# Strassen-form down projection, with one more plain up-projection pair and split operand sums

A Trainium2 kernel in Tile, reviewed for correctness before it was run.

## The reference

~~~python
import math
import jax, jax.numpy as jnp
from jax import lax
import numpy as np
D_MODEL = 1024
BATCH = 1
SEQ = 1024
DEPTH = 1
MEM_LEN = 256
MIX_WIDTH = D_MODEL
GDN_HEADS = 4
GDN_HEAD_DIM = 128
GDN_WIDTH = GDN_HEADS * GDN_HEAD_DIM
CFM_WIDTH = MIX_WIDTH - GDN_WIDTH
GDN_SHORT_CONV = 4
CHUNK = 64
CFM_KERNEL = 31
XATTN_HEADS = 4
XATTN_HEAD_DIM = D_MODEL // XATTN_HEADS
D_FF = 2816
FFN_CONV = 3
EPS = 1e-6
IN_COLS = 4 * GDN_WIDTH + 2 * GDN_HEADS + 2 * CFM_WIDTH
kernel_name = "hybrid_gdn_conformer_xattn_convffn"
def rmsnorm(x, g):
    xf = x.astype(jnp.float32)
    y = xf * lax.rsqrt(jnp.mean(xf * xf, axis=-1, keepdims=True) + EPS)
    return (y * g.astype(jnp.float32)).astype(x.dtype)
def layernorm(x, g, b):
    xf = x.astype(jnp.float32)
    mu = jnp.mean(xf, axis=-1, keepdims=True)
    xc = xf - mu
    var = jnp.mean(xc * xc, axis=-1, keepdims=True)
    return (xc * lax.rsqrt(var + EPS) * g.astype(jnp.float32) + b.astype(jnp.float32)).astype(x.dtype)
def l2norm(x):
    return x * lax.rsqrt(jnp.sum(x * x, axis=-1, keepdims=True) + EPS)
def causal_dwconv(x, w):
    K, C = w.shape
    return lax.conv_general_dilated(
        x, w[:, None, :].astype(x.dtype), window_strides=(1,), padding=[(K - 1, 0)],
        dimension_numbers=("NWC", "WIO", "NWC"), feature_group_count=C)
def gated_delta_rule_chunked(q, k, v, g, beta):
    B, T, H, Dk = q.shape
    Dv = v.shape[-1]
    N = T // CHUNK
    def to_chunks(a):
        a = a.reshape((B, N, CHUNK, H) + a.shape[3:])
        return jnp.moveaxis(a, (1, 3), (0, 2))
    qc = to_chunks(q * (Dk ** -0.5))
    kc = to_chunks(k)
    vc = to_chunks(v)
    bc = to_chunks(beta)
    gc = jnp.cumsum(to_chunks(g), axis=-1)
    idx = jnp.arange(CHUNK)
    causal = idx[:, None] >= idx[None, :]
    strict = idx[:, None] > idx[None, :]
    diff = gc[..., :, None] - gc[..., None, :]
    decay = jnp.where(causal, jnp.exp(jnp.where(causal, diff, 0.0)), 0.0)
    kb = kc * bc[..., None]
    L = jnp.where(strict, jnp.einsum('nbhid,nbhjd->nbhij', kb, kc) * decay, 0.0)
    eye = jnp.eye(CHUNK, dtype=jnp.float32)
    rhs = jnp.concatenate([vc * bc[..., None], kb * jnp.exp(gc)[..., None]], axis=-1)
    sol = lax.linalg.triangular_solve(eye + L, rhs, left_side=True, lower=True, unit_diagonal=True)
    u = sol[..., :Dv]
    w = sol[..., Dv:]
    attn_intra = jnp.einsum('nbhid,nbhjd->nbhij', qc, kc) * decay
    def step(S, inp):
        q_i, k_i, u_i, w_i, g_i, a_i = inp
        v_new = u_i - jnp.einsum('bhcd,bhde->bhce', w_i, S)
        o = (jnp.einsum('bhcd,bhde->bhce', q_i * jnp.exp(g_i)[..., None], S)
             + jnp.einsum('bhij,bhje->bhie', a_i, v_new))
        g_last = g_i[..., -1]
        k_dec = k_i * jnp.exp(g_last[..., None] - g_i)[..., None]
        S = S * jnp.exp(g_last)[..., None, None] + jnp.einsum('bhcd,bhce->bhde', k_dec, v_new)
        return S, o
    S0 = jnp.zeros((B, H, Dk, Dv), jnp.float32)
    _, o = lax.scan(step, S0, (qc, kc, u, w, gc, attn_intra))
    return jnp.moveaxis(o, (0, 2), (1, 3)).reshape(B, T, H, Dv)
def hybrid_mixer(h, w_in, gdn_conv_w, a_log, dt_bias, gdn_norm_g,
                 cfm_dw_w, cfm_dw_b, cfm_ln_g, cfm_ln_b, w_out):
    B, T, _ = h.shape
    z = h @ w_in
    s1 = 3 * GDN_WIDTH
    s2 = 4 * GDN_WIDTH
    s3 = s2 + GDN_HEADS
    s4 = s3 + GDN_HEADS
    qkv, gate, a_logit, b_logit, cfm_in = jnp.split(z, [s1, s2, s3, s4], axis=-1)
    qkv = jax.nn.silu(causal_dwconv(qkv, gdn_conv_w)).astype(jnp.float32)
    q, k, v = jnp.split(qkv, 3, axis=-1)
    shp = (B, T, GDN_HEADS, GDN_HEAD_DIM)
    q = l2norm(q.reshape(shp))
    k = l2norm(k.reshape(shp))
    v = v.reshape(shp)
    g = -jnp.exp(a_log.astype(jnp.float32)) * jax.nn.softplus(
        a_logit.astype(jnp.float32) + dt_bias.astype(jnp.float32))
    beta = jax.nn.sigmoid(b_logit.astype(jnp.float32))
    o = gated_delta_rule_chunked(q, k, v, g, beta)
    o = rmsnorm(o, gdn_norm_g) * jax.nn.silu(gate.astype(jnp.float32).reshape(shp))
    o_gdn = o.reshape(B, T, GDN_WIDTH).astype(h.dtype)
    c = jax.nn.glu(cfm_in, axis=-1)
    c = causal_dwconv(c, cfm_dw_w) + cfm_dw_b
    c = jax.nn.silu(layernorm(c, cfm_ln_g, cfm_ln_b))
    return jnp.concatenate([o_gdn, c], axis=-1) @ w_out
def memory_cross_attention(h, mem_n, w_q, w_kv, w_o):
    B, T, _ = h.shape
    M = mem_n.shape[1]
    q = (h @ w_q).reshape(B, T, XATTN_HEADS, XATTN_HEAD_DIM)
    k, v = jnp.split(mem_n @ w_kv, 2, axis=-1)
    k = k.reshape(B, M, XATTN_HEADS, XATTN_HEAD_DIM)
    v = v.reshape(B, M, XATTN_HEADS, XATTN_HEAD_DIM)
    s = jnp.einsum('bthd,bmhd->bhtm', q, k).astype(jnp.float32) * (XATTN_HEAD_DIM ** -0.5)
    p = jax.nn.softmax(s, axis=-1).astype(h.dtype)
    o = jnp.einsum('bhtm,bmhd->bthd', p, v).reshape(B, T, D_MODEL)
    return o @ w_o
def conv_glu_ffn(h, w_up, conv_w, conv_b, w_down):
    u = causal_dwconv(h @ w_up, conv_w) + conv_b
    a, b = jnp.split(u, 2, axis=-1)
    return (jax.nn.silu(a) * b) @ w_down
def setup_inputs(seed: int = 0) -> dict:
    key = jax.random.key(seed)
    ks = jax.random.split(key, 24)
    f32 = jnp.float32
    def nrm(k, shape, scale):
        return jax.random.normal(k, shape, f32) * scale
    x = nrm(ks[0], (BATCH, SEQ, D_MODEL), 1.0)
    mem = nrm(ks[1], (BATCH, MEM_LEN, D_MODEL), 1.0)
    norm_g = 1.0 + nrm(ks[2], (DEPTH, 6, D_MODEL), 0.05)
    w_in = nrm(ks[3], (DEPTH, D_MODEL, IN_COLS), D_MODEL ** -0.5)
    gdn_conv_w = nrm(ks[4], (DEPTH, GDN_SHORT_CONV, 3 * GDN_WIDTH), GDN_SHORT_CONV ** -0.5)
    gdn_a_log = jnp.log(jax.random.uniform(ks[5], (DEPTH, GDN_HEADS), f32, 1.0, 16.0))
    dt = jnp.exp(jax.random.uniform(ks[6], (DEPTH, GDN_HEADS), f32,
                                    math.log(1e-3), math.log(1e-1)))
    gdn_dt_bias = dt + jnp.log(-jnp.expm1(-dt))
    gdn_norm_g = 1.0 + nrm(ks[7], (DEPTH, GDN_HEAD_DIM), 0.05)
    cfm_dw_w = nrm(ks[8], (DEPTH, CFM_KERNEL, CFM_WIDTH), CFM_KERNEL ** -0.5)
    cfm_dw_b = nrm(ks[9], (DEPTH, CFM_WIDTH), 0.02)
    cfm_ln_g = 1.0 + nrm(ks[10], (DEPTH, CFM_WIDTH), 0.05)
    cfm_ln_b = nrm(ks[11], (DEPTH, CFM_WIDTH), 0.02)
    w_out = nrm(ks[12], (DEPTH, MIX_WIDTH, D_MODEL), MIX_WIDTH ** -0.5)
    mem_norm_g = 1.0 + nrm(ks[13], (DEPTH, D_MODEL), 0.05)
    xa_w_q = nrm(ks[14], (DEPTH, D_MODEL, D_MODEL), D_MODEL ** -0.5)
    xa_w_kv = nrm(ks[15], (DEPTH, D_MODEL, 2 * D_MODEL), D_MODEL ** -0.5)
    xa_w_o = nrm(ks[16], (DEPTH, D_MODEL, D_MODEL), D_MODEL ** -0.5)
    ffn_w_up = nrm(ks[17], (DEPTH, D_MODEL, 2 * D_FF), D_MODEL ** -0.5)
    ffn_conv_w = nrm(ks[18], (DEPTH, FFN_CONV, 2 * D_FF), FFN_CONV ** -0.5)
    ffn_conv_b = nrm(ks[19], (DEPTH, 2 * D_FF), 0.02)
    ffn_w_down = nrm(ks[20], (DEPTH, D_FF, D_MODEL), D_FF ** -0.5)
    return {"x": x, "mem": mem, "norm_g": norm_g, "w_in": w_in, "gdn_conv_w": gdn_conv_w,
            "gdn_a_log": gdn_a_log, "gdn_dt_bias": gdn_dt_bias, "gdn_norm_g": gdn_norm_g,
            "cfm_dw_w": cfm_dw_w, "cfm_dw_b": cfm_dw_b, "cfm_ln_g": cfm_ln_g, "cfm_ln_b": cfm_ln_b,
            "w_out": w_out, "mem_norm_g": mem_norm_g, "xa_w_q": xa_w_q, "xa_w_kv": xa_w_kv,
            "xa_w_o": xa_w_o, "ffn_w_up": ffn_w_up, "ffn_conv_w": ffn_conv_w,
            "ffn_conv_b": ffn_conv_b, "ffn_w_down": ffn_w_down}
def reference(x, mem, norm_g, w_in, gdn_conv_w, gdn_a_log, gdn_dt_bias, gdn_norm_g,
              cfm_dw_w, cfm_dw_b, cfm_ln_g, cfm_ln_b, w_out, mem_norm_g,
              xa_w_q, xa_w_kv, xa_w_o, ffn_w_up, ffn_conv_w, ffn_conv_b, ffn_w_down):
    h = x
    for l in range(DEPTH):
        g = norm_g[l]
        y = hybrid_mixer(rmsnorm(h, g[0]), w_in[l], gdn_conv_w[l], gdn_a_log[l], gdn_dt_bias[l],
                         gdn_norm_g[l], cfm_dw_w[l], cfm_dw_b[l], cfm_ln_g[l], cfm_ln_b[l], w_out[l])
        h = h + rmsnorm(y, g[1])
        y = memory_cross_attention(rmsnorm(h, g[2]), rmsnorm(mem, mem_norm_g[l]),
                                   xa_w_q[l], xa_w_kv[l], xa_w_o[l])
        h = h + rmsnorm(y, g[3])
        y = conv_glu_ffn(rmsnorm(h, g[4]), ffn_w_up[l], ffn_conv_w[l], ffn_conv_b[l], ffn_w_down[l])
        h = h + rmsnorm(y, g[5])
    return h
_drawn_inputs = setup_inputs
def setup_inputs(seed=0):
    import zlib
    import numpy as np
    out = dict(_drawn_inputs(seed))
    spreads = {}
    factors = {'cfm_ln_b': 4.841, 'ffn_conv_b': 4.067}
    for name, (base, spread) in spreads.items():
        noise = np.random.default_rng([zlib.crc32(name.encode()), seed]).standard_normal(out[name].shape)
        drawn = base * np.exp(spread * noise) if base else spread * noise
        out[name] = __import__('jax').numpy.asarray(drawn.astype(out[name].dtype))
    for name, factor in factors.items():
        out[name] = (out[name] * factor).astype(out[name].dtype)
    return out
~~~

## The kernel before

This version passed the check below.

Parts that the change does not touch are left out, as marked.

~~~python
from contextlib import ExitStack
import concourse.bass as bass
import concourse.tile as tile
from concourse import mybir
from concourse._compat import with_exitstack
F32 = mybir.dt.float32
F32R = mybir.dt.float32r
I32 = mybir.dt.int32
AF = mybir.ActivationFunctionType
ALU = mybir.AluOpType
AX = mybir.AxisListType
PSUM = bass.MemoryType.PSUM
DRAM = bass.MemoryType.DRAM
P = 128
T = 1024
D = 1024
KT = 8
M = 256
H = 4
NC = 8
NFF = 22
EPS = 1e-6
O_CONV = 0
O_DW = O_CONV + 12 * 4
O_DB = O_DW + 4 * 31
O_LG = O_DB + 4
O_LB = O_LG + 4
O_FW = O_LB + 4
O_FB = O_FW + 44 * 3
O_GN = O_FB + 44
O_G2 = O_GN + 1
O_GM = O_G2 + 8
O_AL = O_GM + 8
O_DT = O_AL + 4
NPAR = O_DT + 4
C_ID = 0
C_TRI = 128
C_MASK = 256
B = 32
BS = B * P + B
TAP_LAG = 1000
START = "m0 x0 kv0 x1 kv1 x2 kv2 x3 x4 kv3 x5 kv4 x6 x7 kv5 b0 a0 b1 a1 kv6 kv7"
JOIN = ("W0 K0 W1 W2 W3 G0 G1 M0 M1 G2 G3 M2 M3 K1 W4 A0 A1 W5 J0 W6 A2 D0 D1 "
        "G4 G5 M4 M5 G6 G7 M6 M7 T0 T1 T2 T3 W7 J1 D2 D3 A3 S0 T4 T5 T6 T7")
SCAN = ("K8 K9 L0 K10 K11 B0 S1 K12 K13 L1 K14 K15 B1 S2 V0 L2 V1 B2 S3 F3 L3 V2 B3 S4 O3 "
        "W0 S5 V3 P0 S6 W2 S7 W4 F7")
def order(text):
    names = [e.rstrip("0123456789") for e in text.split()]
    return [(n, int(e[len(n):])) for n, e in zip(names, text.split())]
PLAIN = 2
@with_exitstack
def hybrid_layer(
    ctx: ExitStack,
    tc: tile.TileContext,
    x, memt, gains, params, cst, w_in, w_ab, w_kv, w_qt, w_o, w_out, w_up, w_down, out,
):
    nc = tc.nc
    act, dve, pe, sync = nc.scalar, nc.vector, nc.tensor, nc.sync
    def pool(name, bufs=1, side=None, space=None):
        kw = {} if space is DRAM else {"reuse_waits": "tile"}
        if side is not None:
            kw["side"] = side
        if space is not None:
            kw["space"] = space
        return tc.tile_pool(name=name, bufs=bufs, **kw)
    dram = ctx.enter_context(pool("dram", space=DRAM))
    kv_d = dram.tile([P, 8, M], F32, name="kv_d")
    attn_d = dram.tile([H, P, NC, P], F32, name="attn_d")
    mt_d = dram.tile([H, P, NC, P], F32, name="mt_d")
    a_d = dram.tile([KT, P, D], F32, name="a_d")
    vw_d = dram.tile([KT, P, D], F32, name="vw_d")
    gate_d = dram.tile([P, H, T], F32, name="gate_d")
    mix_d = dram.tile([P, H, T], F32, name="mix_d")
    cv_d = dram.tile([P, 4, T], F32, name="cv_d")
    c_d = dram.tile([P, 4, T], F32, name="c_d")
    gc_d = dram.tile([NC * H, P], F32, name="gc_d")
    u_d = dram.tile([H * NC * 4, BS], F32, name="u_d")
    x_d = dram.tile([H * NC * 4, BS], F32, name="x_d")
    h1_d = dram.tile([NC, P, D], F32, name="h1_d")
    h2_d = dram.tile([NC, P, D], F32, name="h2_d")
    mid_d = dram.tile([NFF, P, T], F32, name="mid_d")
    const = ctx.enter_context(pool("const"))
    wpool = ctx.enter_context(pool("wpool"))
    par = const.tile([P, NPAR], F32, name="par")
    ident = const.tile([P, P], F32, name="ident")
    eps = const.tile([P, 1], F32, name="eps")
    nc.gpsimd.memset(eps, EPS)
    psum_es = [ExitStack()]
    psum_pool = [None]
    def set_psum(**tags):
        psum_es[0].close()
        psum_es[0] = ExitStack()
        psum_pool[0] = (psum_es[0].enter_context(pool("ps", space=PSUM)), tags)
    def psum(tag, name):
        p, tags = psum_pool[0]
        return p.tile([P, 512], F32, tag=tag, name=name, bufs=tags[tag])
    def small(n, name, bufs=2, dtype=F32):
        return const.tile([P, n], dtype, tag=f"sm_{name}", name=name, bufs=bufs)
    def row_gain(i, pool):
        g = pool.tile([P, D], F32, tag="gb", name=f"gb{i}", bufs=1)
        sync.dma_start(out=g, in_=gains[i:i + 1, :].to_broadcast([P, D]))
        return g
    def split(w, raw, gain=None):
        if gain is None:
            act.activation(w[:, 0], raw, AF.Copy)
            dve.tensor_tensor(w[:, 1], raw, w[:, 0], op=ALU.subtract)
        else:
            act.activation(w[:, 0], raw, AF.Identity, scale=gain)
            dve.scalar_tensor_tensor(out=w[:, 1], in0=raw, scalar=gain, in1=w[:, 0],
                                     op0=ALU.mult, op1=ALU.subtract)
    def raw_tile(shape, name):
        return wpool.tile(list(shape), F32, tag="raw", name=f"raw_{name}", bufs=2)
    W, W2, WX = range(3)
    wpools = {W: (wpool, "w", 4)}
    specs, spec_at, w_ready = [], {}, {}
    def plan(name, src, gain=None, where=W):
        spec_at[name] = len(specs)
        specs.append((name, src, gain, where))
    w_next = [0]
    def weight(name, ahead=2):
        last = spec_at[name] + ahead
        while w_next[0] <= min(last, len(specs) - 1):
            nm, src, gain, where = specs[w_next[0]]
            if where not in wpools:
                break
            raw = raw_tile((P, D), nm)
            sync.dma_start(out=raw, in_=src)
            wp, tag, bufs = wpools[where]
            w = wp.tile([P, 2, D], F32R, tag=tag, name=f"w_{nm}", bufs=bufs)
            split(w, raw, gain)
            w_ready[nm] = w
            w_next[0] += 1
        return w_ready[name]
    cfm = lambda i: [("b", i), ("a", i)]
    qkv = lambda h: [("k", h), ("q", h), ("v", h)]
    in_order = (cfm(1) + qkv(0) + cfm(2) + qkv(1) + cfm(3)
                + [("k", 2), ("k", 3), ("q", 2), ("q", 3), ("v", 2), ("v", 3)] + [("g", i) for i in range(4)])
    col = {"q": 0, "k": 4, "v": 8, "g": 12, "a": 16, "b": 20}
    for kind, i in order(START):
        if kind == "kv":
            plan(f"kv{i}", w_kv[i])
        elif kind in "ab" and i == 0:
            plan(f"in{col[kind]}", w_in[col[kind]])
    for kind, i in in_order:
        j = col[kind] + i
        plan(f"in{j}", w_in[j])
    for k in range(KT):
        plan(f"q{k}", w_qt[k], where=(W, W2)[k // 2 % 2])
    for j in range(8, 16):
        plan(f"kv{j}", w_kv[j], where=W2)
    for k in range(KT):
        plan(f"o{k}", w_o[k], where=(W, W2)[k % 2])
    for k in range(KT):
        plan(f"wo{k}", w_out[k], where=(W, W, W, W, W2, WX, WX, WX)[k])
    for k in range(KT):
        plan(f"wa{k}", a_d[k], gain=par[:, O_G2 + k:O_G2 + k + 1], where=(WX, W)[k // 4])
    for k in range(KT):
        plan(f"wv{k}", vw_d[k], where=(WX, W)[k // 4])
    for j in (0, NFF, 1, 1 + NFF):
        plan(f"up{j}", w_up[j])
    def rsqrt(a, n, name):
        y = small(n, f"{name}_y", dtype=I32)
        u = small(n, f"{name}_u")
        dve.tensor_scalar(y, a.bitcast(I32), 1, None, op0=ALU.logical_shift_right)
        dve.tensor_scalar(y, y, -1.0, float(0x5F3759DF), op0=ALU.mult, op1=ALU.add)
        yf = y.bitcast(F32)
        for _ in range(3):
            dve.scalar_tensor_tensor(out=u, in0=yf, scalar=-0.5, in1=yf, op0=ALU.mult, op1=ALU.mult)
            dve.tensor_tensor(u, u, a, op=ALU.mult)
            dve.scalar_tensor_tensor(out=yf, in0=u, scalar=1.5, in1=yf, op0=ALU.add, op1=ALU.mult)
        return yf
    def sqrt_r(ssq, n, name, d=D):
        a = small(n, f"{name}_a")
        y = small(n, f"{name}_y")
        u = small(n, f"{name}_u")
        act.activation(y, ssq, AF.Sqrt, scale=1.0 / d, bias=eps)
        dve.tensor_scalar(a, ssq, -0.5 / d, -0.5 * EPS, op0=ALU.mult, op1=ALU.add)
        dve.reciprocal(y, y)
# ... lines 179 to 181 left out
    def rms_r(ssq, n, name, d=D):
        a = small(n, f"{name}_a")
        dve.tensor_scalar(a, ssq, 1.0 / d, EPS, op0=ALU.mult, op1=ALU.add)
        return rsqrt(a, n, name)
    def transpose_split(src, hi, lo, name):
        for q in range(2):
            tp = psum("g", f"tp_{name}_{q}")
# ... lines 189 to 191 left out
            v = tp.rearrange("p (k t) -> p k t", k=4)
            act.activation(hi(q), v, AF.Copy)
            dve.tensor_tensor(lo(q), v, hi(q), op=ALU.subtract)
    def mm3(o, wh, wl, xh, xl, start, stop, onto=False):
        pe.matmul(o, lhsT=wh, rhs=xh, start=start, stop=False, skip_group_check=onto)
        pe.matmul(o, lhsT=wh, rhs=xl, start=False, stop=False, skip_group_check=onto)
        pe.matmul(o, lhsT=wl, rhs=xh, start=False, stop=stop, skip_group_check=onto)
    HS = (slice(0, 512), slice(512, 1024))
    set_psum(mm=4, g=4)
    kqv_es = ExitStack()
    kqv = kqv_es.enter_context(pool("kqv"))
    def kqv_tile(shape, name, dtype=F32):
        return kqv.tile(shape, dtype, tag="kqv", name=name, bufs=6)
# ... lines 205 to 208 left out
    def big(name):
        return tg.tile([P, NC, P], F32, tag="big", name=name, bufs=4)
    def t_tile(tag, name, shape=(P, T)):
        return t1.tile(list(shape), F32, tag=tag, name=name, bufs=2)
    xT = [xp.tile([P, KT, T], F32R, name=f"xT{i}") for i in range(2)]
    def mem_lhs(raw_of, tile_of):
        res = []
        for q in range(2):
            raw = raw_of(q)
            sync.dma_start(out=raw, in_=memt[:, 4 * q:4 * q + 4])
            w = tile_of([P, 2, 4, M], f"memT{q}_{len(w_ready)}", F32R)
            for k in range(4):
                g = par[:, O_GM + 4 * q + k:O_GM + 4 * q + k + 1]
                act.activation(w[:, 0, k], raw[:, k], AF.Identity, scale=g)
                dve.scalar_tensor_tensor(out=w[:, 1, k], in0=raw[:, k], scalar=g, in1=w[:, 0, k],
                                         op0=ALU.mult, op1=ALU.subtract)
            res.append(w)
        return res
    def kv_tile(j, memT):
        w = weight(f"kv{j}")
        o = psum("mm", f"kv_ps{j}")[:, :M]
        for k in range(KT):
            c = slice(k * P, (k + 1) * P)
            xm = memT[k // 4]
            mm3(o, w[:, 0, c], w[:, 1, c], xm[:, 0, k % 4], xm[:, 1, k % 4], k == 0, k == KT - 1)
        if j >= 8:
            v = vsp[(j - 8) // 4]
            act.activation(v[:, 0, j % 4], o, AF.Copy)
            dve.tensor_tensor(v[:, 1, j % 4], o, v[:, 0, j % 4], op=ALU.subtract)
            return
        if j % 2 == 0:
            kvs[0] = wpool.tile([P, 2, M], F32, tag="st", name=f"kvs{j}", bufs=2)
# ... lines 241 to 243 left out
    vsp = []
    kvs = [None]
    warm = small(1, "warm", bufs=1)
    act.activation(warm, eps, AF.Sqrt)
    nc.scalar.dma_start(out=par, in_=params)
    mraw = kqv_tile([P, KT, M], "mraw")
    memT = mem_lhs(lambda q: mraw[:, 4 * q:4 * q + 4], kqv_tile)
    weight("kv0", ahead=1)
    nc.scalar.dma_start(out=ident, in_=cst[:, C_ID:C_ID + P])
    g0 = t_tile("u", "g0")
    sync.dma_start(out=g0, in_=gains[0:1, :].to_broadcast([P, D]))
    sq = t_tile("u", "sq")
    def x_tile(t):
        s = slice(t * P, (t + 1) * P)
        xn = big(f"xr{t}").rearrange("p c i -> p (c i)")
        nc.scalar.dma_start(out=xn, in_=x[s, :])
        ssq = small(1, "ssq0")
        act.activation(sq, xn, AF.Square, accum_out=ssq)
        r = sqrt_r(ssq, 1, "r0")
        dve.scalar_tensor_tensor(out=xn, in0=xn, scalar=r, in1=g0, op0=ALU.mult, op1=ALU.mult)
        transpose_split(xn, lambda q: xT[0][:, 4 * q:4 * q + 4, s],
                        lambda q: xT[1][:, 4 * q:4 * q + 4, s], f"x{t}")
    def proj(j, hfs=(0, 1)):
        w = weight(f"in{j}")
        o = {i: psum("mm", f"pj{j}_{i}") for i in hfs}
        for i in hfs:
            for k in range(KT):
                c = slice(k * P, (k + 1) * P)
                mm3(o[i], w[:, 0, c], w[:, 1, c], xT[0][:, k, HS[i]], xT[1][:, k, HS[i]], k == 0, k == KT - 1)
        return o
    sgs = {}
    def glu_gate(i, hfs=(0, 1)):
        o = proj(20 + i, hfs)
        if i not in sgs:
            sgs[i] = t_tile("sg", f"sg{i}")
        for n in hfs:
            act.activation(sgs[i][:, HS[n]], o[n], AF.Sigmoid)
    def glu_mult(i, hfs=(0, 1)):
        o = proj(16 + i, hfs)
        for n in hfs:
            dve.tensor_tensor(sgs[i][:, HS[n]], o[n], sgs[i][:, HS[n]], op=ALU.mult)
    def glu_taps(i):
        sg = sgs[i]
        ca = t_tile("ca", f"ca{i}")
        wb = O_DW + 31 * i
        act.activation(ca, sg, AF.Identity, scale=par[:, wb + 30:wb + 31], bias=par[:, O_DB + i:O_DB + i + 1])
        def tap(d):
            dve.scalar_tensor_tensor(out=ca[:, d:], in0=sg[:, :T - d], scalar=par[:, wb + 30 - d:wb + 31 - d],
# ... lines 292 to 302 left out
    ones = mr[:, 3, 0:P]
    nc.gpsimd.memset(ones, 1.0)
    def mem_factors():
        rp = psum("g", "rp")[:, 0:M]
        for q in range(2):
            mq = t_tile("ca", f"mq{q}", (P, 4, M))
            act.activation(mq, mraw[:, 4 * q:4 * q + 4], AF.Square)
            for k in range(4):
                pe.matmul(rp, lhsT=ones, rhs=mq[:, k], start=q + k == 0, stop=q + k == 4)
# ... lines 312 to 329 left out
    rm = const.tile([P, 2], F32, name="rm")
# ... lines 331 to 334 left out
    gsc = const.tile([P, 11, NC, H], F32, name="gsc")
    A_, B_, GC, EG, EGN, EDL, EL, BP, QE, NK, EDB = (gsc[:, i] for i in range(11))
# ... lines 337 to 424 left out
    def token_ssq(src, dst, name):
        for q in range(2):
# ... lines 427 to 430 left out
            for i in range(4):
                jk = const.tile([P, P], F32, tag="junk", name=f"jk_{name}", bufs=2)
# ... lines 433 to 455 left out
    pend = []
    def flush(keep=0):
        while len(pend) > keep:
            pend.pop(0)()
# ... lines 460 to 473 left out
    causal = tg.tile([P, P], F32, name="causal")
# ... lines 475 to 537 left out
    def load_blocks(h):
        hb = slice(h * B, (h + 1) * B)
        sync.dma_start(out=bib[0][hb], in_=blocks(u_d)[hb])
    def open_blocks(done):
        for tag in ("sg", "ca"):
            t = t_tile(tag, f"b_{tag}")
# ... lines 544 to 548 left out
    def base_inverse():
        bi, bx = bib
        bt = tg.tile([P, B * B // 4], F32, name="bt")
# ... lines 552 to 582 left out
    def kv_split(q):
        raw = raw_tile((P, 4, M), f"kvr{q}")
        sync.dma_start(out=raw, in_=kv_d[:, 4 * q:4 * q + 4])
        w = wpool.tile([P, 2, 4, M], F32R, tag="w", name=f"kvw{q}", bufs=4)
        split(w, raw)
        return w
    def a_head(h, ksp):
        ws = [weight(f"q{2 * h + d}", ahead=0) for d in range(2)]
        for q in range(4):
            stp, tag = ((wpool, "st"), (sc, "kd"), (sc, "ln"))[(4 * h + q) % 3]
            st = stp.tile([P, 2, M], F32, tag=tag, name=f"as{h}_{q}", bufs=2)
# ... lines 594 to 607 left out
    def vw_head(h):
        ws = [weight(f"o{2 * h + d}", ahead=1) for d in range(2)]
        for mt in range(2):
            for n in range(2):
                st = wpool.tile([P, 512], F32, tag="st", name=f"vs{h}_{mt}_{n}", bufs=2)
# ... lines 613 to 626 left out
    attn = [ip.tile([P, NC, P], F32, name=f"attn{h}") for h in range(H)]
    t2a = gi.enter_context(pool("t2a"))
    t2b = gi.enter_context(pool("t2b"))
    Mt = [t2b.tile([P, NC, P], F32, name=f"M{h}") for h in range(H)]
    mask = t2b.tile([P, P], F32, name="mask")
# ... lines 632 to 638 left out
    def join(q):
# ... lines 640 to 643 left out
        def s1(h):
# ... lines 645 to 647 left out
            R[h] = t2a.tile([P, 4, P], F32, tag="R", name=f"R{h}_{q}", bufs=2)
# ... lines 649 to 653 left out
            Pm[h] = t2a.tile([P, 4, P], F32, tag="Pm", name=f"Pm{h}_{q}", bufs=3)
# ... lines 655 to 679 left out
    S = [sc.tile([P, 2, P], F32, name=f"S{g}") for g in range(2)]
    Os = []
    so = [None]
    def step(c):
# ... lines 684 to 687 left out
        O = sop.tile([P, H, P], F32, tag="O", name=f"O{c}", bufs=6)
        Os.append(O)
        kd = sc.tile([P, H, P], F32, tag="kd", name=f"kd{c}", bufs=2)
# ... lines 691 to 697 left out
        for g in range(2):
            if c > 0:
# ... lines 700 to 703 left out
                r_ = sc.tile([P, 2, P], F32, tag="r", name=f"r{c}_{g}", bufs=3)
# ... lines 705 to 711 left out
        for g in range(2):
# ... lines 713 to 715 left out
            yy[g] = sc.tile([P, 2, P], F32, tag="y", name=f"y{c}_{g}", bufs=3)
            dve.tensor_copy(yy[g], yp[:, 0:256].rearrange("p (i d) -> p i d", i=2))
        for g in range(2):
# ... lines 719 to 738 left out
            for i in range(2):
                h = 2 * g + i
                jk = const.tile([P, P], F32, tag="junk", name=f"jo{c}_{h}", bufs=2)
                act.activation(jk, op[:, i * P:(i + 1) * P], AF.Square,
                               accum_out=so[0][:, (c % 4) * 4 + h:(c % 4) * 4 + h + 1])
    def ln(t):
        ts = slice(t * P, (t + 1) * P)
        cn = lnp[0].tile([P, 4, P], F32, tag="ln", name=f"ln{t}", bufs=2)
# ... lines 747 to 769 left out
    def finish(c):
# ... lines 771 to 779 left out
        def out_heads():
            for h in range(H):
                gate = sop.tile([P, 512], F32, tag="gate", name=f"gate{c}_{h}", bufs=2)
# ... lines 783 to 790 left out
    w_tile = lambda shape, name, dtype: wpool.tile(shape, dtype, tag="w", name=name, bufs=4)
    G = [big(f"G{h}") for h in range(H)]
# ... lines 793 to 822 left out
    for kind, n in order(SCAN):
# ... lines 824 to 837 left out
        elif kind == "P":
            prep(n, lambda shape, name: wpools[W2][0].tile(shape, F32R, tag="w2", name=name, bufs=2))
# ... lines 840 to 851 left out
    def a_tile(shape, name, dtype=F32R):
        return ap_.tile(shape, dtype, tag="a", name=name, bufs=9)
    def wk(name):
        return wkp.tile([P, D], F32, tag="wk", name=name, bufs=4)
    def token_mm(at, pre, name, kouter=False):
        o = [psum("mm", f"{name}_{n}") for n in range(2)]
        ws = [weight(f"{pre}{k}", ahead=0) for k in range(KT)]
# ... lines 859 to 863 left out
        return o
    def post_norm(o, gb, y, res, rfn):
        ss = small(2, "pn_ss")
        for n in range(2):
# ... lines 868 to 876 left out
    sc2 = const.tile([P, NC], F32, name="sc2")
    hT, pT = [], []
    def to_lhs(lst, src, name):
        def f():
            ht = a_tile([P, 2, KT, P], name)
            transpose_split(src, lambda k: ht[:, 0, 4 * k:4 * k + 4], lambda k: ht[:, 1, 4 * k:4 * k + 4], name)
            lst.append(ht)
        return f
    ENDS = (0, NC - 1)
    weight("wo7", ahead=0)
    prep(1, a_tile)
    for t in range(NC):
        xr = wk(f"xr{t}")
        sync.dma_start(out=xr, in_=x[t * P:(t + 1) * P, :])
        if 0 < t < NC - 2:
            prep(t + 2, a_tile)
        o = token_mm(mxt.pop(t), "wo", f"wo{t}", t in ENDS)
        if t == 0:
            fo()
# ... lines 896 to 898 left out
        for n in [n for n in lbs if n < NC]:
            lbs.pop(n)()
        if t + 4 < NC:
            lbs[t + 4] = ln(t + 4)
        flush()
        y = wk(f"h1{t}")
        post_norm(o, g1, y, xr, rms_r)
        nc.scalar.dma_start(out=h1_d[t], in_=y)
        ss = small(1, "ss2")
        act.activation(xr, y, AF.Square, accum_out=ss)
        r = rms_r(ss, 1, "r2")
        dve.tensor_scalar(sc2[:, t:t + 1], r, 1.0 / 16, None, op0=ALU.mult)
        pend.append(to_lhs(hT, y, f"hT{t}"))
    for t in range(NC):
        if t == NC - 1:
            flush()
        o = token_mm(hT[t], "wa", f"sc{t}", t in ENDS)
        flush()
        mx = small(4, "mx")
        for n in range(2):
            dve.tensor_reduce(mx[:, 2 * n:2 * n + 2], o[n].rearrange("p (h m) -> p h m", h=2), axis=AX.X, op=ALU.max)
        nb = small(4, "nb")
        dve.tensor_scalar(nb, mx, sc2[:, t:t + 1], -1.0, op0=ALU.mult, op1=ALU.mult)
        pr = wk(f"p{t}")
        sm = small(4, "sm")
        for h in range(H):
            act.activation(pr[:, h * M:(h + 1) * M], o[h // 2][:, (h % 2) * M:(h % 2 + 1) * M], AF.Exp,
                           bias=nb[:, h:h + 1], scale=sc2[:, t:t + 1], accum_out=sm[:, h:h + 1])
        rs = small(4, "rs")
        dve.reciprocal(rs, sm)
        for h in range(H):
            dve.tensor_scalar(pr[:, h * M:(h + 1) * M], pr[:, h * M:(h + 1) * M], rs[:, h:h + 1], None, op0=ALU.mult)
        pend.append(to_lhs(pT, pr, f"pT{t}"))
    so_es.close()
    w2es.close()
# ... lines 934 to 937 left out
    for n in range(2):
        g = wpool.tile([P, 512], F32, tag="st", name=f"g4{n}", bufs=2)
        sync.dma_start(out=g, in_=gains[4:5, HS[n]].to_broadcast([P, 512]))
        g4.append(g)
    x3 = [[[], []], [[], []]]
    for t in range(NC):
        hf = t // 4
        hr = wk(f"hr{t}")
        sync.dma_start(out=hr, in_=h1_d[t])
        if t == NC - 1:
            flush()
        o = token_mm(pT[t], "wv", f"y{t}", t in ENDS)
        flush()
        if t % 4 == 0:
            for i in range(2):
                for q in range(2):
                    nm = f"x3_{hf}_{i}_{q}"
                    x3[hf][i].append(x8.tile([P, 4, 512], F32R, tag="x8", name=nm, bufs=4) if hf == 0
                                     else a_tile([P, 4, 512], nm))
        y = wk(f"h2{t}")
        post_norm(o, g3, y, hr, sqrt_r)
        nc.scalar.dma_start(out=h2_d[t], in_=y)
        ss = small(1, "ss4")
        act.activation(hr, y, AF.Square, accum_out=ss)
        r = sqrt_r(ss, 1, "r4")
        for n in range(2):
            dve.scalar_tensor_tensor(out=hr[:, HS[n]], in0=y[:, HS[n]], scalar=r, in1=g4[n],
                                     op0=ALU.mult, op1=ALU.mult)
        s = slice((t % 4) * P, (t % 4 + 1) * P)
        pend.append(lambda hr=hr, hf=hf, s=s, t=t: transpose_split(
            hr, lambda k: x3[hf][0][k][:, :, s], lambda k: x3[hf][1][k][:, :, s], f"x3{t}"))
    def up_half(jj, o, i):
        w = weight(f"up{jj}", ahead=2)
        for k in range(KT):
            c = slice(k * P, (k + 1) * P)
            mm3(o, w[:, 0, c], w[:, 1, c], x3[i][0][k // 4][:, k % 4], x3[i][1][k // 4][:, k % 4],
                k == 0, k == KT - 1)
    def conv3(j, ua):
        u, a = ua[:, 0], ua[:, 1]
        fw = lambda n: par[:, O_FW + 3 * j + n:O_FW + 3 * j + n + 1]
        act.activation(a, u, AF.Identity, scale=fw(2), bias=par[:, O_FB + j:O_FB + j + 1])
        for d in range(1, 3):
            dve.scalar_tensor_tensor(out=a[:, d:], in0=u[:, :T - d], scalar=fw(2 - d), in1=a[:, d:],
                                     op0=ALU.mult, op1=ALU.add)
        return a
    def gate_mid(j, a, b):
        act.activation(a, a, AF.Silu)
        dve.tensor_tensor(a, a, b, op=ALU.mult)
        nc.scalar.dma_start(out=mid_d[j], in_=a)
    WOPS = (("A11", "S2"), ("S1", "S3"), ("A12", "S4"), ("A22",))
    def up_operands(j):
        r = []
        for jj in (j, j + NFF):
            raw = raw_tile((P, D), f"up{jj}")
            sync.dma_start(out=raw, in_=w_up[jj])
            r.append(raw)
        op = {"A11": r[0][:, HS[0]], "A12": r[0][:, HS[1]], "A21": r[1][:, HS[0]], "A22": r[1][:, HS[1]]}
        sm = [tp.tile([P, 2, 512], F32, tag="tmp", name=f"sums{j}_{n}", bufs=2) for n in range(2)]
        for n, (s, p, m, alu) in enumerate((("S1", "A21", "A22", ALU.add), ("S2", "S1", "A11", ALU.subtract),
                                            ("S3", "A11", "A21", ALU.subtract),
                                            ("S4", "A12", "S2", ALU.subtract))):
            op[s] = sm[n // 2][:, n % 2]
            nc.gpsimd.tensor_tensor(op[s], op[p], op[m], op=alu)
        res = {}
        for n, names in enumerate(WOPS):
            w = wpool.tile([P, len(names), 2, 512], F32R, tag="w", name=f"wst{j}_{n}", bufs=4)
            for i, s in enumerate(names):
                act.activation(w[:, i, 0], op[s], AF.Copy)
                dve.tensor_tensor(w[:, i, 1], op[s], w[:, i, 0], op=ALU.subtract)
                res[s] = (w[:, i, 0], w[:, i, 1])
        return res
    def half_product(o, w, xx, start):
        for k in range(4):
            c = slice(k * P, (k + 1) * P)
            mm3(o, w[0][:, c], w[1][:, c], xx[0][:, k], xx[1][:, k], start and k == 0, k == 3, not start)
    def strassen_pair(j, W_, ua, ub):
        b = [psum("b", f"st{j}_{n}") for n in range(4)]
        p1 = wpool.tile([P, 512], F32, tag="st", name=f"p{j}", bufs=2)
        u3 = gbp.tile([P, 512], F32, tag="gb", name=f"u3_{j}", bufs=1)
        half_product(b[0], W_["A11"], X["B11"], True)
        act.activation(p1, b[0], AF.Copy)
        half_product(b[1], W_["S2"], X["T2"], True)
        dve.tensor_tensor(p1, b[1], p1, op=ALU.add)
        half_product(b[2], W_["S1"], X["T1"], True)
        dve.tensor_tensor(u3, b[2], p1, op=ALU.add)
        half_product(b[3], W_["S3"], X["T3"], True)
        dve.tensor_tensor(ub[:, 0, HS[1]], b[3], u3, op=ALU.add)
        half_product(b[0], W_["A12"], X["B21"], False)
        act.activation(ua[:, 0, HS[0]], b[0], AF.Copy)
        half_product(b[2], W_["S4"], X["B22"], False)
        dve.tensor_tensor(ua[:, 0, HS[1]], b[2], p1, op=ALU.add)
        half_product(b[3], W_["A22"], X["T4"], False)
        dve.tensor_tensor(ub[:, 0, HS[0]], b[3], p1, op=ALU.add)
        a = conv3(j, ua)
        gate_mid(j, a, conv3(j + NFF, ub))
    X = {}
    def x_combinations(tiles):
        for n, (hf, q) in {"B11": (0, 0), "B21": (0, 1), "B12": (1, 0), "B22": (1, 1)}.items():
            X[n] = (x3[hf][0][q], x3[hf][1][q])
        X.update(tiles)
        for c in range(8):
            s = slice(c * 64, c * 64 + 64)
            xr = tp.tile([P, 4, 4, 64], F32, tag="tmp", name=f"xr{c}", bufs=2)
            raw = {}
            for i, n in enumerate(("B11", "B12", "B22", "B21")):
                raw[n] = xr[:, i]
                nc.gpsimd.tensor_tensor(raw[n], X[n][0][:, :, s], X[n][1][:, :, s], op=ALU.add)
            for o, p, m in (("T1", "B12", "B11"), ("T3", "B22", "B12"), ("T2", "B22", "T1"), ("T4", "B21", "T2")):
                raw[o] = raw[{"T1": "B11", "T3": "B12", "T2": "B22", "T4": "B21"}[o]]
                dve.tensor_tensor(raw[o], raw[p], raw[m], op=ALU.subtract)
            for n in ("T2", "T1", "T3", "T4"):
                act.activation(X[n][0][:, :, s], raw[n], AF.Copy)
                dve.tensor_tensor(X[n][1][:, :, s], raw[n], X[n][0][:, :, s], op=ALU.subtract)
    def plain_mm(jj, i):
        os_[jj, i] = psum("mm", f"up{jj}_{i}")
        up_half(jj, os_[jj, i], i)
    def plain_out(j):
        res = []
        for n, jj in enumerate((j, j + NFF)):
            ua = (a_tile([P, 2, T], f"ua{jj}", F32) if n == 0 else
                  tp.tile([P, 2, T], F32, tag="ua", name=f"ua{jj}", bufs=1))
            for i in range(2):
                act.activation(ua[:, 0, HS[i]], os_[jj, i], AF.Copy)
            res.append(conv3(jj, ua))
        gate_mid(j, *res)
    os_ = {}
    for jj in (0, NFF, 1):
        plain_mm(jj, 0)
    flush()
    wx_es.close()
    up_es = ExitStack()
    tp = up_es.enter_context(pool("tp"))
    tt = lambda n, i: (a_tile([P, 4, 512], f"xT{n}{i}") if n in (1, 2) else
                       tp.tile([P, 4, 512], F32R, tag="t", name=f"xT{n}{i}", bufs=4))
    for jj in (0, NFF):
        plain_mm(jj, 1)
    plain_out(0)
    x_combinations({f"T{n}": (tt(n, 0), tt(n, 1)) for n in (2, 1, 3, 4)})
    plain_mm(1, 1)
    for i in range(2):
        plain_mm(1 + NFF, i)
    plain_out(1)
    ops = {2: up_operands(2)}
    set_psum(b=8)
    for j in range(PLAIN, NFF):
        if j + 1 < NFF:
            ops[j + 1] = up_operands(j + 1)
        strassen_pair(j, ops.pop(j), a_tile([P, 2, T], f"ua{j}", F32),
                      a_tile([P, 2, T], f"ua{j + NFF}", F32) if j % 2 else
                      tp.tile([P, 2, T], F32, tag="ua", name=f"ua{j + NFF}", bufs=1))
    up_es.close()
    ap_es.close()
    x8_es.close()
    dr = ctx.enter_context(pool("dr", side="right"))
    dl = ctx.enter_context(pool("dl"))
    g5 = row_gain(5, gbp)
    yacc = [dl.tile([P, D], F32, name=f"yacc{t}") for t in range(NC)]
    ss5 = small(NC * 3, "ss5", bufs=1)
    LAST = 6
    def down_operands(n, k):
        late = n == 1 and k >= NFF - LAST
        raw = raw_tile((P, T), f"md{n}_{k}")
        sync.dma_start(out=raw, in_=mid_d[k])
        md = (dl.tile([P, 2, T], F32R, tag="md2", name=f"md{n}_{k}", bufs=LAST) if late else
              dr.tile([P, 2, T], F32R, tag="md", name=f"md{n}_{k}", bufs=4))
        split(md, raw)
        rw = wpool.tile([P, 512], F32, tag="st", name=f"rdn{n}_{k}", bufs=2)
        sync.dma_start(out=rw, in_=w_down[k][:, HS[n]])
        w = (dl.tile([P, 2, 512], F32R, tag="wd2", name=f"wd{n}_{k}", bufs=LAST) if late else
             wpool.tile([P, 2, 512], F32R, tag="w", name=f"wd{n}_{k}", bufs=4))
        split(w, rw)
        return md, w
    def final(t, cols, fin):
        s = slice(t * P, (t + 1) * P)
        s1 = small(1, "s5")
        dve.tensor_tensor(s1, ss5[:, 3 * t:3 * t + 1], ss5[:, 3 * t + 1:3 * t + 2], op=ALU.add)
        if len(cols) == 3:
            dve.tensor_tensor(s1, s1, ss5[:, 3 * t + 2:3 * t + 3], op=ALU.add)
        r = sqrt_r(s1, 1, "r5")
        for n, c in enumerate(cols):
            dve.scalar_tensor_tensor(out=fin[:, c], in0=yacc[t][:, c], scalar=r, in1=fin[:, c],
                                     op0=ALU.mult, op1=ALU.add)
            (sync, nc.scalar)[n % 2].dma_start(out=out[s, c], in_=fin[:, c])
    def down_out(o, t, n, c):
        act.activation(o_junk(c), o, AF.Square, accum_out=ss5[:, 3 * t + n:3 * t + n + 1])
        dve.tensor_tensor(yacc[t][:, c], o, g5[:, c], op=ALU.mult)
    def o_junk(c):
        return dl.tile([P, 512], F32, tag="junk", name="sqj", bufs=2)[:, 0:c.stop - c.start]
    todo = [(n, k) for n in range(2) for k in range(NFF)]
    dops = {}
    def fetch(upto):
        while todo and len(dops) <= upto:
            nk = todo.pop(0)
            dops[nk] = down_operands(*nk)
    for n in range(2):
        o = [psum("b", f"dn{n}_{t}") for t in range(NC)]
        early = NFF if n == 0 else NFF - LAST
        for k in range(early):
            fetch(2)
            md, w = dops.pop((n, k))
            for t in range(NC):
                s = slice(t * P, (t + 1) * P)
                mm3(o[t], md[:, 0, s], md[:, 1, s], w[:, 0], w[:, 1], k == 0,
                    k == (early if t == NC - 1 else NFF) - 1)
                if k == NFF - 1:
                    down_out(o[t], t, 0, HS[0])
    fetch(NFF)
    for t in range(NC):
        s = slice(t * P, (t + 1) * P)
        fin = dl.tile([P, D], F32, tag="fin", name=f"fin{t}", bufs=2)
        sync.dma_start(out=fin, in_=h2_d[t])
        cols = [slice(0, 512)] + ([slice(512, 768), slice(768, 1024)] if t == NC - 1 else [slice(512, 1024)])
        for i, c in enumerate(cols[1:]):
            oc = o[t][:, c.start - 512:c.stop - 512]
            wc = slice(c.start - 512, c.stop - 512)
            for k in range(NFF - LAST, NFF):
                md, w = dops[1, k]
                mm3(oc, md[:, 0, s], md[:, 1, s], w[:, 0, wc], w[:, 1, wc], False, k == NFF - 1,
                    len(cols) == 3)
            down_out(oc, t, 1 + i, c)
            if i == 0:
                flush()
        pend.append(lambda t=t, cols=cols, fin=fin: final(t, cols, fin))
    flush()
    psum_es[0].close()
def _consts():
    import numpy as np
    i = np.arange(P)
    parts = [np.eye(P), i[:, None] <= i[None, :]]
    a, b = i[:, None] // B, i[None, :] // B
    parts.append((a % 2 == 0) & (b == a + 1))
    return np.concatenate([np.asarray(p, np.float32) for p in parts], axis=1)
def _layout(inp):
    import numpy as np
    f = {k: np.asarray(v) for k, v in inp.items()}
    def cols(w):
        n = w.shape[1] // P
        return np.ascontiguousarray(w.reshape(KT, P, n, P).transpose(2, 1, 0, 3)).reshape(n, P, D)
    def chan(w):
        k, c = w.shape
# ... lines 1178 to 1183 left out
    a["gains"] = np.concatenate([f["norm_g"][0], f["mem_norm_g"]], axis=0)
    rep = lambda v: np.broadcast_to(v.reshape(1, -1), (P, v.size))
    a["params"] = np.concatenate([
        chan(f["gdn_conv_w"][0]), chan(f["cfm_dw_w"][0]), chan(f["cfm_dw_b"]), chan(f["cfm_ln_g"]),
# ... lines 1188 to 1190 left out
    a["cst"] = _consts()
    a["w_in"] = cols(w_in_m)
    a["w_ab"] = w_in[:, 2048:2056].reshape(KT, P, 8).transpose(1, 0, 2)
    a["w_kv"] = cols(f["xa_w_kv"][0])
    a["w_qt"] = f["xa_w_q"][0].T.reshape(KT, P, D)
    a["w_o"] = f["xa_w_o"][0].reshape(KT, P, D)
    a["w_out"] = f["w_out"][0].reshape(KT, P, D)
    a["w_up"] = cols(f["ffn_w_up"][0])
    a["w_down"] = f["ffn_w_down"][0].reshape(NFF, P, D)
    return {k: np.ascontiguousarray(v, dtype=np.float32) for k, v in a.items()}
_INS = ["x", "memt", "gains", "params", "cst", "w_in", "w_ab", "w_kv", "w_qt", "w_o", "w_out", "w_up", "w_down"]
def kernel(**inputs):
    import concourse.bacc as bacc
    from concourse.bass_utils import run_bass_kernel_spmd
    arrays = {f"in_{k}": v for k, v in _layout(inputs).items()}
    nc = bacc.Bacc("TRN2", target_bir_lowering=False, num_devices=1)
    args = [nc.dram_tensor(f"in_{k}", arrays[f"in_{k}"].shape, F32, kind="ExternalInput").ap() for k in _INS]
    args.append(nc.dram_tensor("out_0", (T, D), F32, kind="ExternalOutput").ap())
# ... lines 1209 to 1213 left out
~~~

## The change

The down projection becomes one level of Strassen: seven half-size products over token halves, even/odd `mid` tiles and column halves, in place of eight. `mid` blocks stay resident in SBUF, products alternate between two sets of four PSUM banks, and M6 and M7 accumulate directly onto a negated M2 and onto M1. The up projection handles a third channel pair with ordinary matmuls (`PLAIN = 3`) and splits `x_combinations` into two halves placed between them, so the PE has work while the Strassen operands are formed. The last four steps of M7 run token tile by token tile so that the final normalisation overlaps the matmuls.

~~~diff
--- before.py
+++ after.py
@@ -46,9 +46,9 @@
         "W0 S5 V3 P0 S6 W2 S7 W4 F7")
 def order(text):
     names = [e.rstrip("0123456789") for e in text.split()]
     return [(n, int(e[len(n):])) for n, e in zip(names, text.split())]
-PLAIN = 2
+PLAIN = 3
 @with_exitstack
 def hybrid_layer(
     ctx: ExitStack,
     tc: tile.TileContext,
@@ -155,9 +155,9 @@
     for k in range(KT):
         plan(f"wa{k}", a_d[k], gain=par[:, O_G2 + k:O_G2 + k + 1], where=(WX, W)[k // 4])
     for k in range(KT):
         plan(f"wv{k}", vw_d[k], where=(WX, W)[k // 4])
-    for j in (0, NFF, 1, 1 + NFF):
+    for j in (0, NFF, 1, 1 + NFF, 2, 2 + NFF):
         plan(f"up{j}", w_up[j])
     def rsqrt(a, n, name):
         y = small(n, f"{name}_y", dtype=I32)
         u = small(n, f"{name}_u")
@@ -1030,13 +1030,10 @@
         dve.tensor_tensor(ub[:, 0, HS[0]], b[3], p1, op=ALU.add)
         a = conv3(j, ua)
         gate_mid(j, a, conv3(j + NFF, ub))
     X = {}
-    def x_combinations(tiles):
-        for n, (hf, q) in {"B11": (0, 0), "B21": (0, 1), "B12": (1, 0), "B22": (1, 1)}.items():
-            X[n] = (x3[hf][0][q], x3[hf][1][q])
-        X.update(tiles)
-        for c in range(8):
+    def x_combinations(cs):
+        for c in cs:
             s = slice(c * 64, c * 64 + 64)
             xr = tp.tile([P, 4, 4, 64], F32, tag="tmp", name=f"xr{c}", bufs=2)
             raw = {}
             for i, n in enumerate(("B11", "B12", "B22", "B21")):
@@ -1071,14 +1068,22 @@
                        tp.tile([P, 4, 512], F32R, tag="t", name=f"xT{n}{i}", bufs=4))
     for jj in (0, NFF):
         plain_mm(jj, 1)
     plain_out(0)
-    x_combinations({f"T{n}": (tt(n, 0), tt(n, 1)) for n in (2, 1, 3, 4)})
+    for n, (hf, q) in {"B11": (0, 0), "B21": (0, 1), "B12": (1, 0), "B22": (1, 1)}.items():
+        X[n] = (x3[hf][0][q], x3[hf][1][q])
+    X.update({f"T{n}": (tt(n, 0), tt(n, 1)) for n in (2, 1, 3, 4)})
+    x_combinations(range(4))
     plain_mm(1, 1)
     for i in range(2):
         plain_mm(1 + NFF, i)
     plain_out(1)
-    ops = {2: up_operands(2)}
+    x_combinations(range(4, 8))
+    for jj in (2, 2 + NFF):
+        for i in range(2):
+            plain_mm(jj, i)
+    plain_out(2)
+    ops = {PLAIN: up_operands(PLAIN)}
     set_psum(b=8)
     for j in range(PLAIN, NFF):
         if j + 1 < NFF:
             ops[j + 1] = up_operands(j + 1)
@@ -1090,76 +1095,139 @@
     x8_es.close()
     dr = ctx.enter_context(pool("dr", side="right"))
     dl = ctx.enter_context(pool("dl"))
     g5 = row_gain(5, gbp)
+    NP = NFF // 2
     yacc = [dl.tile([P, D], F32, name=f"yacc{t}") for t in range(NC)]
-    ss5 = small(NC * 3, "ss5", bufs=1)
-    LAST = 6
-    def down_operands(n, k):
-        late = n == 1 and k >= NFF - LAST
-        raw = raw_tile((P, T), f"md{n}_{k}")
-        sync.dma_start(out=raw, in_=mid_d[k])
-        md = (dl.tile([P, 2, T], F32R, tag="md2", name=f"md{n}_{k}", bufs=LAST) if late else
-              dr.tile([P, 2, T], F32R, tag="md", name=f"md{n}_{k}", bufs=4))
-        split(md, raw)
-        rw = wpool.tile([P, 512], F32, tag="st", name=f"rdn{n}_{k}", bufs=2)
-        sync.dma_start(out=rw, in_=w_down[k][:, HS[n]])
-        w = (dl.tile([P, 2, 512], F32R, tag="wd2", name=f"wd{n}_{k}", bufs=LAST) if late else
-             wpool.tile([P, 2, 512], F32R, tag="w", name=f"wd{n}_{k}", bufs=4))
-        split(w, rw)
-        return md, w
-    def final(t, cols, fin):
-        s = slice(t * P, (t + 1) * P)
+    ss5 = small(NC * 2, "ss5", bufs=1)
+    LAST = 4
+    PRODS = (("M4", ("22",), ("21", "11", -1)), ("M3", ("11",), ("12", "22", -1)),
+             ("M5", ("11", "12", 1), ("22",)), ("M2", ("21", "22", 1), ("11",)),
+             ("M1", ("11", "22", 1), ("11", "22", 1)), ("M6", ("21", "11", -1), ("11", "12", 1)),
+             ("M7", ("12", "22", -1), ("21", "22", 1)))
+    res = {}
+    def a_block(b, kp):
+        if (b, kp) not in res:
+            res[b, kp] = (dr if b == "22" and kp < 8 else dl).tile([P, 512], F32, name=f"ma{b}_{kp}")
+            sync.dma_start(out=res[b, kp], in_=mid_d[2 * kp + int(b[1]) - 1][:, HS[int(b[0]) - 1]])
+        return res[b, kp]
+    n_step = [0]
+    def down_operands(m, kp):
+        name, ab, bb = PRODS[m]
+        p, tag = ((wpool, "raw"), (dr, "braw"))[n_step[0] % 2]
+        n_step[0] += 1
+        A_s = [a_block(b, kp) for b in ab[:2]]
+        rb = p.tile([P, 2, 512], F32, tag=tag, name=f"rb{name}_{kp}", bufs=2)
+        at = lambda b: w_down[2 * kp + int(b[0]) - 1][:, HS[int(b[1]) - 1]]
+        bs = bb[:2]
+        for i, b in enumerate(bs):
+            sync.dma_start(out=rb[:, i], in_=at(b))
+        w = wpool.tile([P, 2, 2, 512], F32R, tag="w", name=f"w{name}_{kp}", bufs=4)
+        sums = None
+        if len(ab) == 3 or len(bb) == 3:
+            sums = dr.tile([P, 2, 512], F32, tag="sum", name=f"s{name}_{kp}", bufs=2)
+        alu = lambda s: ALU.add if s > 0 else ALU.subtract
+        if len(ab) == 3:
+            nc.gpsimd.tensor_tensor(sums[:, 0], A_s[0], A_s[1], op=alu(ab[2]))
+        if len(bb) == 3:
+            (dve if len(ab) == 3 else nc.gpsimd).tensor_tensor(sums[:, 1], rb[:, 0], rb[:, 1], op=alu(bb[2]))
+        if len(ab) == 3 and len(bb) == 3:
+            split(w, sums)
+        else:
+            for i, r in enumerate((sums[:, 0] if len(ab) == 3 else A_s[0], sums[:, 1] if len(bb) == 3 else rb[:, 0])):
+                if name == "M2" and i == 1:
+                    act.activation(w[:, 0, i], r, AF.Copy, scale=-1.0)
+                    dve.scalar_tensor_tensor(out=w[:, 1, i], in0=r, scalar=-1.0, in1=w[:, 0, i],
+                                             op0=ALU.mult, op1=ALU.subtract)
+                else:
+                    act.activation(w[:, 0, i], r, AF.Copy)
+                    dve.tensor_tensor(w[:, 1, i], r, w[:, 0, i], op=ALU.subtract)
+        return w
+    def square(t, n):
+        jk = dl.tile([P, 512], F32, tag="junk", name="sqj", bufs=2)
+        act.activation(jk, yacc[t][:, HS[n]], AF.Square, accum_out=ss5[:, 2 * t + n:2 * t + n + 1])
+    def add_to(t, n, o, sign=1):
+        y = yacc[t][:, HS[n]]
+        dve.tensor_tensor(y, y, o, op=ALU.add if sign > 0 else ALU.subtract)
+    def gained(t, n):
+        y = yacc[t][:, HS[n]]
+        dve.tensor_tensor(y, y, g5[:, HS[n]], op=ALU.mult)
+    def final(t, fin, first):
+        r = sqrt_r(ss5_sum(t), 1, "r5")
+        for i, n in enumerate((first, 1 - first)):
+            dve.scalar_tensor_tensor(out=fin[:, HS[n]], in0=yacc[t][:, HS[n]], scalar=r, in1=fin[:, HS[n]],
+                                     op0=ALU.mult, op1=ALU.add)
+            (sync, nc.scalar)[i].dma_start(out=out[t * P:(t + 1) * P, HS[n]], in_=fin[:, HS[n]])
+    def ss5_sum(t):
         s1 = small(1, "s5")
-        dve.tensor_tensor(s1, ss5[:, 3 * t:3 * t + 1], ss5[:, 3 * t + 1:3 * t + 2], op=ALU.add)
-        if len(cols) == 3:
-            dve.tensor_tensor(s1, s1, ss5[:, 3 * t + 2:3 * t + 3], op=ALU.add)
-        r = sqrt_r(s1, 1, "r5")
-        for n, c in enumerate(cols):
-            dve.scalar_tensor_tensor(out=fin[:, c], in0=yacc[t][:, c], scalar=r, in1=fin[:, c],
-                                     op0=ALU.mult, op1=ALU.add)
-            (sync, nc.scalar)[n % 2].dma_start(out=out[s, c], in_=fin[:, c])
-    def down_out(o, t, n, c):
-        act.activation(o_junk(c), o, AF.Square, accum_out=ss5[:, 3 * t + n:3 * t + n + 1])
-        dve.tensor_tensor(yacc[t][:, c], o, g5[:, c], op=ALU.mult)
-    def o_junk(c):
-        return dl.tile([P, 512], F32, tag="junk", name="sqj", bufs=2)[:, 0:c.stop - c.start]
-    todo = [(n, k) for n in range(2) for k in range(NFF)]
-    dops = {}
-    def fetch(upto):
-        while todo and len(dops) <= upto:
-            nk = todo.pop(0)
-            dops[nk] = down_operands(*nk)
-    for n in range(2):
-        o = [psum("b", f"dn{n}_{t}") for t in range(NC)]
-        early = NFF if n == 0 else NFF - LAST
-        for k in range(early):
-            fetch(2)
-            md, w = dops.pop((n, k))
-            for t in range(NC):
-                s = slice(t * P, (t + 1) * P)
-                mm3(o[t], md[:, 0, s], md[:, 1, s], w[:, 0], w[:, 1], k == 0,
-                    k == (early if t == NC - 1 else NFF) - 1)
-                if k == NFF - 1:
-                    down_out(o[t], t, 0, HS[0])
-    fetch(NFF)
-    for t in range(NC):
-        s = slice(t * P, (t + 1) * P)
+        dve.tensor_tensor(s1, ss5[:, 2 * t:2 * t + 1], ss5[:, 2 * t + 1:2 * t + 2], op=ALU.add)
+        return s1
+    def residual(t):
         fin = dl.tile([P, D], F32, tag="fin", name=f"fin{t}", bufs=2)
         sync.dma_start(out=fin, in_=h2_d[t])
-        cols = [slice(0, 512)] + ([slice(512, 768), slice(768, 1024)] if t == NC - 1 else [slice(512, 1024)])
-        for i, c in enumerate(cols[1:]):
-            oc = o[t][:, c.start - 512:c.stop - 512]
-            wc = slice(c.start - 512, c.stop - 512)
-            for k in range(NFF - LAST, NFF):
-                md, w = dops[1, k]
-                mm3(oc, md[:, 0, s], md[:, 1, s], w[:, 0, wc], w[:, 1, wc], False, k == NFF - 1,
-                    len(cols) == 3)
-            down_out(oc, t, 1 + i, c)
-            if i == 0:
-                flush()
-        pend.append(lambda t=t, cols=cols, fin=fin: final(t, cols, fin))
+        return fin
+    def done(name, q, o):
+        lo, hi = q, q + 4
+        if name == "M4":
+            act.activation(yacc[hi][:, HS[0]], o, AF.Copy)
+            act.activation(yacc[lo][:, HS[0]], o, AF.Copy)
+        elif name == "M3":
+            act.activation(yacc[lo][:, HS[1]], o, AF.Copy)
+            act.activation(yacc[hi][:, HS[1]], o, AF.Copy)
+        elif name == "M5":
+            add_to(lo, 0, o, -1)
+            add_to(lo, 1, o)
+            square(lo, 1)
+            gained(lo, 1)
+        elif name == "M2":
+            add_to(hi, 0, o, -1)
+            square(hi, 0)
+            gained(hi, 0)
+        elif name == "M1":
+            add_to(hi, 1, o)
+        elif name == "M6":
+            add_to(hi, 1, o)
+            square(hi, 1)
+            gained(hi, 1)
+            pend.append(lambda: final(hi, residual(hi), 0))
+        else:
+            add_to(lo, 0, o)
+            square(lo, 0)
+            gained(lo, 0)
+            final(lo, fins.pop(lo), 1)
+    fins = {}
+    todo = [(m, kp) for m in range(len(PRODS)) for kp in range(NP)]
+    dops = {}
+    def fetch(n):
+        while todo and len(dops) < n:
+            s = todo.pop(0)
+            dops[s] = down_operands(*s)
+    def step_mm(o, w, q, start, stop, onto):
+        s = slice(q * P, (q + 1) * P)
+        mm3(o, w[:, 0, 0, s], w[:, 1, 0, s], w[:, 0, 1], w[:, 1, 1], start, stop, onto)
+    banks = [None, None]
+    for m, (name, _, _) in enumerate(PRODS):
+        onto = name in ("M6", "M7")
+        if not onto:
+            banks[m % 2] = [psum("b", f"{name}_{q}") for q in range(4)]
+        o = banks[m % 2]
+        early = NP - LAST if name == "M7" else NP
+        for kp in range(early):
+            fetch(4)
+            w = dops.pop((m, kp))
+            for q in range(4):
+                step_mm(o[q], w, q, kp == 0 and not onto, kp == NP - 1, onto)
+                if kp == NP - 1:
+                    done(name, q, o[q])
+            if pend and name == "M7" and kp % 2:
+                pend.pop(0)()
     flush()
+    fetch(LAST)
+    for q in range(4):
+        fins[q] = residual(q)
+        for kp in range(NP - LAST, NP):
+            step_mm(banks[0][q], dops[len(PRODS) - 1, kp], q, False, kp == NP - 1, True)
+        done("M7", q, banks[0][q])
     psum_es[0].close()
 def _consts():
     import numpy as np
     i = np.arange(P)
~~~

## The check

The check is the build for the chip, then a run in the instruction-level simulator with its race detector on. The run must end, and the outputs must be finite and agree with the reference within bounds. The ways it can end:

A. it passes
B. a data race: two accesses to the same memory (SBUF, PSUM or DRAM) that nothing orders, a PSUM bank conflict among them
C. a semaphore race: a wait that different increments can meet, or an increment or clear that is not ordered with a wait and can change what the wait sees
D. deadlock or hang: instructions wait on each other for ever, whether the build finds the cycle, the simulator stops, or the run times out
E. NaN or inf turns up in an output or on the way
F. wrong values: finite, but they differ from the reference by more than the check allows
G. a read of memory that was never written or still holds another tile's data, or an access out of bounds
H. the build refuses the kernel: no space, an operand or instruction that the hardware rules do not allow, or a check of the builder such as low-precision accumulation
I. the chip stops the program with an error

## The review, before the run

**Algebra.** `a_block` reads K tile `2*kp + int(b[1]) - 1` and token half `b[0]`. `at` reads K tile `2*kp + int(b[0]) - 1` and column half `b[1]`. The seven rows of `PRODS` are the standard Strassen products.
- C11 (`lo`,0): M4 copied, M5 subtracted, then M1+M7 added.
- C12 (`lo`,1): M3 copied, M5 added.
- C21 (`hi`,0): M4 copied. The bank holds −M2 because B11 is negated, and `add_to(hi, 0, o, -1)` subtracts it, giving M4+M2.
- C22 (`hi`,1): M3, plus M1, plus (−M2+M6).

All four are correct. Each `square` precedes its `gained`, and every half is complete by then.

**PSUM.** M4, M5 and M1 use `banks[0]`; M3 and M2 use `banks[1]`. Eight `b` slots hold two sets of four. M6 (m=5) lands on M2's tiles and M7 (m=6) on M1's, with `start` false and `skip_group_check` true. `strassen_pair` already reuses a stopped bank this way. The PSUM page says a matmul without the first flag adds where the written bit is set. M1 and M2 set those bits over all 512 columns, and only reads intervene. DVE's read of M1 comes before M7's writes in the trace and is tracked on the same tile.

**Slots in the down phase.** `fetch(4)` holds steps kp to kp+3 in four `w` slots, and the new one waits only for step kp−1. M7 stops early at kp=6 with 7, 8 and 9 held. `fetch(LAST)` adds 10, filling exactly four. `raw`, `braw` and `sum` are freed by the operand sums and the splits. `fin` has two slots, freed by output DMAs of earlier tiles.

**Deferred work.** `pend` gets four finals from M6. Kp 1, 3 and 5 of M7 pop three and `flush()` the last. `hi` is local to each `done` call, so the lambda binds correctly.

**SBUF.** The old `dl` was 32+48+24+4+8 = 116 KiB and `dr` 32 KiB. The new `dl` is yacc 32, 36 blocks at 2 KiB = 72, junk 4 and fin 8, again 116. The new `dr` is 16+8+8 = 32 KiB. The new `raw` and `w` tiles keep the 4 and 8 KiB sizes, so the footprint is unchanged.

**Least trusted place: `weight("up1", ahead=2)`.** It now prefetches up2 as a fifth `w` tile while up0, up22, up1 and up23 hold four slots, and `plain_mm(0, 1)` still has to read up0. The up2 split waits for that matmul, which depends on x3, PSUM and up0 but not on up2. Other work may be scheduled past the waiting split. The existing loop already over-commits this way: `ops[j + 1] = up_operands(j + 1)` precedes `strassen_pair(j, ...)` on the same four slots. There is no cycle.

**The `a` tag, nine slots.** x3 half 1 takes four, T1 and T2 take four, and ua0, ua1 and ua2 share the last in turn. The third plain pair keeps B12 alive longer. Strassen never reads B12, so two slots return before j=3 needs both ua3 and ua25. The sequence fits.

**X combinations.** Columns 0–3 and 4–7 are both written before any Strassen read. `T3` and `T4` fill the four `t` slots.

**Uninitialised reads.** With a single B block only `rb[:, 0]` is written and read. A half-filled `sums` is read only in its written half, and `split(w, sums)` runs only when both are filled.

**Operands and numerics.** `AF.Copy, scale=-1.0` is the one new form; the ScalarE page gives ACTIVATE a scale, and the low part is computed against the stored high part. One Strassen level over three-term splits adds a small constant to near-fp32 error. The passing up projection already does the same.

**DRAM.** `mid_d` and `h2_d` reads are of tracked tiles, and all 16 output halves are written once.

Chances: A 89%, B 1%, C 0.5%, D 3.5%, E 0.5%, F 2%, G 1%, H 2%, I 0.5%.

Forecast: A

## The result

The version passed the check. It also gave the right result on a Trainium2 chip.

## Which parts matter

Each of these was run through the same check:

- the change without its part at lines 50 to 50 (from `PLAIN = 2`) of the kernel before: passed the check
- the change without its part at lines 1094 to 1162 (from `yacc = [dl.tile([P, D], F32, name=f"yacc{t}") for t in range(NC)]`) of the kernel before: passed the check

## Why

The version passed, and both runs with a part left out passed as well. No run above shows a failure, so the reasons below come from the code and the slips named are not run.

**Accumulating onto finished banks.** M7 goes onto M1's tiles and M6 onto M2's, because `banks[m % 2]` is replaced only when `not onto`. The Trainium skill's PSUM page says that a matmul without the first flag adds where the written bit is set. M1 and M2 set those bits over all 512 columns and only reads come between. `done("M1", ...)` reads the bank before M7 adds to it, and both use the same tile, so Tile orders them. With `kp == 0` alone as the start condition, M7 would have overwritten M1, and the first quarter of the result would have lost a term.

**The sign of M2.** Its B block is negated by `AF.Copy, scale=-1.0`, and the low part uses `scalar=-1.0` against the stored high part. The bank therefore holds −M2. `add_to(hi, 0, o, -1)` yields M4+M2, and M6 on top yields −M2+M6. Without the negation in both parts of the split the bank would have held M2, and C21 and C22 would have been finite and wrong.

**Norm before gain.** Every completed half runs `square` and then `gained`. The reverse order would have put the gain into the mean square.

**Four `w` slots in the down phase.** `fetch(4)` at step kp holds kp to kp+3, so the new tile waits only for step kp−1, which lies earlier in the code. M7's main loop ends after kp=6 with 7, 8 and 9 held. `fetch(LAST)` adds 10, which makes four. A larger `LAST` would have held more unread tiles than there are slots.

**Five weights in four `w` slots.** In code order the waiter comes first: `plain_mm(1, 0)` prefetches up2, whose split needs up0's slot. The holder's last reader, `plain_mm(0, 1)`, comes later. It also needs the last x3 transposes from `flush()`, whose evacuations run on ACT and DVE, the engines of the waiting split. None of that work needs up2, and Tile may move ready work ahead, so there is no cycle. The passing kernel already relied on this: `up_operands(j + 1)` stands before `strassen_pair(j, ...)` on the same slots, and that pair's evacuations use ACT and DVE too.

**Space.** The left pool keeps 116 KiB and the right one 32 KiB. The 44 resident blocks fit because eight of them sit in `dr` and the old `md`, `md2` and `wd2` tiles are gone.

**Deferred finals.** `hi` is local to one call of `done`, so each lambda keeps its own tile number. A lambda over the loop's `q` would have normalised one tile four times.

**What the partial runs decide.** Without the down-projection part, the old loop passes with the new up projection. With `PLAIN = 2`, the channel pair 2 is computed by plain matmuls and again by Strassen, writing `mid_d[2]` twice. That passes too, so those two writes and the reads are ordered. Neither part needs the other.

**What stays open.** The error margin is not shown, nor how near the slots came to a stall. The new down projection was not run with the entire old up projection.

## On a chip

The result states that the version also gave the right result on a Trainium2 chip, so the accumulation onto finished banks worked there with the written bits as the chip keeps them. Nothing shown tells how long it took, or how it behaves with other inputs.

## The review in hindsight

The review was right. Two steps decided it. It expanded all seven rows of `PRODS` into the four output quarters and found that the bank of M2 holds −M2, which makes both the subtraction and the later M6 accumulation correct. It also counted the `w` slots through the end of M7: "M7 stops early at kp=6 with 7, 8 and 9 held. `fetch(LAST)` adds 10, filling exactly four."

Its least trusted place, the fifth weight, was well chosen, and the precedent in `up_operands(j + 1)` is a true match.

One step there was thin. It said the matmul "depends on x3, PSUM and up0 but not on up2". It did not add that the last x3 writes come from the `flush()` after the prefetch and use ACT and DVE, the engines of the waiting split. Safety therefore rests on reordering within those engines, not only on the PE running ahead. The sentence "Other work may be scheduled past the waiting split" covers this, but the chain was not written out.

## What to carry to other kernels

When a product is accumulated onto a finished PSUM bank, check that the earlier matmuls set the written bits over the same columns and partitions, that only reads come between, and that the sign left in the bank is the one the later sum needs. When a prefetch asks for more tiles than its tag has slots, list everything the holder's last reader depends on, with its engines, and confirm that none of it needs the waiting tile. When operands are held for a late tail, count the held tiles at the switch and not only in the steady loop.
